# A change to a kernel

A Trainium2 kernel in Tile. Each change is traced through the code before it is run; then its result is given, and at the end why.

## The inputs

From the reference program:

~~~python
D_MODEL = 1024
BATCH = 1
SEQ = 512
DEPTH = 2
GRID_W = 64
CTX_LEN = 256
N_MOD = 9
FFN_HIDDEN = 2816
NORM_EPS = 1e-6
ROPE_THETA = 10000.0
Q_BLOCK = 128
DIFF_HEADS = 4
DIFF_HD = 64
MLA_HEADS = 4
MLA_Q_RANK = 256
MLA_KV_RANK = 128
MLA_NOPE = 128
MLA_ROPE = 64
MLA_V = 128
MLA_SCALE = (MLA_NOPE + MLA_ROPE) ** -0.5
SSD_HEADS = 16
SSD_HD = 64
SSD_INNER = SSD_HEADS * SSD_HD
SSD_GROUPS = 4
SSD_STATE = 128
SSD_CONV = 5
SSD_CHUNK = 128
NA_HEADS = 8
NA_HD = 64
NA_WIN_R = 8
NA_WIN_C = 16
DIFF_W = DIFF_HEADS * 2 * DIFF_HD
MLA_OUT = MLA_HEADS * MLA_V
AB_SIZES = (DIFF_W, DIFF_W, DIFF_W, MLA_Q_RANK, MLA_KV_RANK, MLA_ROPE)
IN_AB = DIFF_W * 3 + MLA_Q_RANK + MLA_KV_RANK + MLA_ROPE
MIX_AB = DIFF_W + MLA_OUT
SSD_CONV_CH = SSD_INNER + 2 * SSD_GROUPS * SSD_STATE
NA_W = NA_HEADS * NA_HD
CD_SIZES = (SSD_INNER, SSD_CONV_CH, 2 * SSD_HEADS, NA_W, NA_W, NA_W)
IN_CD = SSD_INNER + SSD_CONV_CH + 2 * SSD_HEADS + 3 * NA_W
MIX_CD = SSD_INNER + NA_W
~~~

The reference program's inputs, by name, type and shape:

~~~text
x: float32 [1, 512, 1024]
c: float32 [1, 1024]
ctx: float32 [1, 256, 1024]
c_ctx: float32 [1024]
w_mod: float32 [2, 1024, 9216]
b_mod: float32 [2, 9216]
g_ffn1: float32 [2, 1024]
w_ffn1_in: float32 [2, 1024, 5632]
w_ffn1_out: float32 [2, 2816, 1024]
g_mix: float32 [2, 1024]
g_ffn2: float32 [2, 1024]
w_ffn2_in: float32 [2, 1024, 5632]
w_ffn2_out: float32 [2, 2816, 1024]
ab_w_in: float32 [1, 1024, 1984]
ab_lam_q1: float32 [1, 64]
ab_lam_k1: float32 [1, 64]
ab_lam_q2: float32 [1, 64]
ab_lam_k2: float32 [1, 64]
ab_g_subln: float32 [1, 128]
ab_g_q: float32 [1, 256]
ab_w_uq: float32 [1, 256, 768]
ab_g_kv: float32 [1, 128]
ab_w_ukv: float32 [1, 128, 1024]
ab_w_out: float32 [1, 1024, 1024]
cd_w_in: float32 [1, 1024, 4640]
cd_conv_w: float32 [1, 5, 2048]
cd_conv_b: float32 [1, 2048]
cd_dt_bias: float32 [1, 2, 16]
cd_a_log: float32 [1, 2, 16]
cd_d_skip: float32 [1, 2, 16]
cd_g_norm: float32 [1, 1024]
cd_rpb: float32 [1, 8, 15, 31]
cd_w_out: float32 [1, 1536, 1024]
g_final: float32 [1024]
~~~

## The kernel

This version passes the check below. Parts that the changes do not touch are left out, as marked.

~~~python
import math
from contextlib import ExitStack
import numpy as np
import concourse.bass as bass
import concourse.tile as tile
from concourse import mybir
F32 = mybir.dt.float32
F32R = mybir.dt.float32r
BF16 = mybir.dt.bfloat16
AF = mybir.ActivationFunctionType
ALU = mybir.AluOpType
AX = mybir.AxisListType
P = 128
D = 1024
KD = D // P
NX = 512
NC = 256
T = NX + NC
FF = 2816
NFT = FF // P
EPS = 1e-6
GRID_W = 64
SLOT = 776
NU = 38
STREAMS = ((0, 0, NX), (1, NX, NC))
FINE = ((0, 0, 256), (0, 256, 256), (1, NX, NC))
def fine(streams):
    return FINE if len(streams) == 2 else FINE[:2]
class Acc:
    def __init__(self, parts):
        self.parts = parts
    def at(self, m, c0, n):
        for (p0, ap) in self.parts:
            if p0 <= c0 and c0 + n <= p0 + ap.shape[-1]:
                return ap[:m, c0 - p0:c0 - p0 + n]
        raise AssertionError
    def pieces(self, total):
        out = []
        for (p0, ap) in self.parts:
            n = min(ap.shape[-1], total - p0)
            if n > 0:
                out.append((p0, n, ap[:, :n]))
        return out
MLA_SCALE = 192.0 ** -0.5
LAMBDA_INIT = 0.8 - 0.6 * math.exp(0.0)
ROT = [(i + 16) % 32 for i in range(32)]
CONST_COLS = 128 + 256 + 2 + 128
class Hybrid:
    def __init__(self, es, tc, a):
        self.tc, self.nc, self.a = tc, tc.nc, a
        pool = lambda n, b, **k: es.enter_context(tc.tile_pool(name=n, bufs=b, **k))
        self.pc = pool("cst", 1)
        self.pwr = pool("wr", 4)
        self.pwh = pool("wh", 3)
        self.pe = pool("e", 2)
        self.pu = pool("u", NU)
        self.psm = pool("sm", 6)
        self.pps = pool("ps", 2, space=bass.MemoryType.PSUM)
        self.ppb = pool("pb", 4, space=bass.MemoryType.PSUM)
        self.pd = pool("dr", 1, space=bass.MemoryType.DRAM)
        self.bg = []
    def u(self, n=T, dt=F32, name="u"):
        t = self.pu.tile([P, SLOT], dt, tag="u", name=name)
        return t[:, :n]
    def sm(self, n, name, bufs=None, dt=F32):
        k = {} if bufs is None else {"bufs": bufs}
        return self.psm.tile([P, n], dt, tag=f"sm_{name}", name=name, **k)
    def ps(self, name="ps"):
        return self.pps.tile([P, 1024], F32, tag="ps", name=name)
    def pb(self, name="pb"):
        return self.ppb.tile([P, 512], F32, tag="pb", name=name)
    def wraw(self, src):
        n = src.shape[-1]
        r = self.pwr.tile([P, 1024], F32, tag="wr", name="wraw")[:, :n]
        self.nc.sync.dma_start(r, src)
        return r
    def wload(self, src, pool=False):
        nc = self.nc
        n = src.shape[-1]
        r = self.wraw(src)
        H = self.pwh.tile([P, 1024], F32R, tag="wH", name="wH")[:, :n]
        L = self.pwh.tile([P, 1024], F32R, tag="wL", name="wL")[:, :n]
        nc.scalar.copy(H, r)
        (nc.gpsimd if pool else nc.vector).tensor_tensor(L, r, H.bitcast(F32), ALU.subtract)
        return H, L
    def mm3(self, out, l, r, start, stop):
        mm = self.nc.tensor.matmul
        mm(out, l[0], r[0], start=start, stop=False)
        mm(out, l[0], r[1], start=False, stop=False)
        mm(out, l[1], r[0], start=False, stop=stop)
    def acc2(self, name):
        return Acc([(0, self.ps(name))])
    def acc2b(self, name):
        return Acc([(0, self.pb(name)), (NX, self.pb(name))])
    def accs(self, n, name):
        return [self.acc2(name) if i < 2 else self.acc2b(name) for i in range(n)]
    def proj(self, blocks, streams, rhs, nk):
        for (s, c0, n) in streams:
            for k in range(nk):
                for acc, (WH, WL), w0, wk, m in blocks:
                    lo = w0 + wk * k
                    self.mm3(acc.at(m, c0, n), (WH[:, lo:lo + m], WL[:, lo:lo + m]),
                             (rhs[0][k][:, c0:c0 + n], rhs[1][k][:, c0:c0 + n]), k == 0, k == nk - 1)
    def split(self, src, H, L, pool=False):
        nc = self.nc
        nc.scalar.copy(H, src)
        (nc.gpsimd if pool else nc.vector).tensor_tensor(L, src, H.bitcast(F32), ALU.subtract)
    def evac_split(self, src, H, L, scale=None):
        nc = self.nc
        if scale is None:
            nc.scalar.copy(H, src)
            nc.vector.tensor_tensor(L, src, H.bitcast(F32), ALU.subtract)
        else:
            nc.scalar.activation(H, src, AF.Identity, scale=scale)
            nc.vector.scalar_tensor_tensor(L, src, scale, H.bitcast(F32), ALU.mult, ALU.subtract)
    def tick(self, n):
        for _ in range(n):
            if self.bg:
                self.bg.pop(0)()
    def pipeline(self, items):
        active = []
        def step():
            for g in list(reversed(active)):
                try:
                    next(g)
                except StopIteration:
                    active.remove(g)
        for it in items:
            if callable(it):
                it()
            else:
                active.append(it)
                step()
        while active:
            step()
    def load(self):
        nc, a = self.nc, self.a
        c = self.pc
        self.cst = c.tile([P, CONST_COLS], F32, name="cst")
        nc.scalar.dma_start(self.cst, a["consts"])
        self.ident = self.cst[:, 0:128]
        self.tri2 = self.cst[:, 128:384]
        self.sel = self.cst[:, 384:386]
        self.ones = self.cst[:, 386:514]
        self.x = c.tile([P, KD, T], F32, name="x")
        self.bmod = c.tile([P, 2, 9, KD], F32, name="bmod")
        nc.scalar.dma_start(self.bmod, a["bmod"])
        self.gcol = c.tile([P, 7, KD], F32, name="gcol")
        nc.scalar.dma_start(self.gcol, a["gcol"])
        self.neghalf = c.tile([P, 8], F32, name="neghalf")
        nc.gpsimd.memset(self.neghalf, -0.5)
        self.mod = [c.tile([P, 9, KD, 2], F32, name=f"mod{l}") for l in range(2)]
        self.gsc = c.tile([P, 6, KD, 2], F32, name="gsc")
        self.half = c.tile([P, 4, KD, 2], F32, name="half")
    def load_x(self):
        for k in range(KD):
            self.nc.sync.dma_start(self.x[:, k], self.a["xT"][:, k])
    def silu_c(self):
        nc, a = self.nc, self.a
        cc = self.sm(KD * 2, "ccol", 1)
        nc.scalar.dma_start(cc, a["ccol"])
        self.sc = self.pc.tile([P, KD, 32], F32, name="sc")
        nc.gpsimd.memset(self.sc, 0.0)
        nc.scalar.activation(self.sc[:, :, 0:2], cc.rearrange("p (k s) -> p k s", s=2), AF.Silu)
    def silu_rows(self):
        nc, a = self.nc, self.a
        self.cb = []
        for s in range(2):
            row = []
            for h in range(2):
                t = self.u(512, name="cb")
                nc.scalar.dma_start(t, a["crow"][s:s + 1, h * 512:(h + 1) * 512].to_broadcast((P, 512)))
                nc.scalar.activation(t, t, AF.Silu)
                row.append(t)
            self.cb.append(row)
    def mod_first(self, dt):
        nc = self.nc
        acc = self.pb("modacc")
        for hf in range(2):
            r = self.wraw(self.a["wmodA"][dt][:, hf * 1024:(hf + 1) * 1024])
            for i in range(4):
                nc.tensor.matmul(acc[32 * i:32 * i + 32, 0:256], self.sc[:, hf * 4 + i, :], r[:, i * 256:(i + 1) * 256],
                                 start=hf == 0, stop=hf == 1, tile_position=(0, 32 * i))
        s = self.u(256, name="modrow")
        nc.vector.tensor_copy(s, acc[:, 0:256])
        cp = self.pb("modcol")
        for j in range(2):
            nc.tensor.matmul(cp[:, 2 * j:2 * j + 2], s[:, j * 128:(j + 1) * 128], self.sel, start=True, stop=True)
        for j in range(2):
            nc.vector.tensor_scalar(self.mod[0][:, j, dt], cp[:, 2 * j:2 * j + 2], self.bmod[:, 0, j, dt:dt + 1], None, ALU.add)
        self.gscale(0, 0, dt)
    def gscale(self, l, which, dt=None):
        sl = slice(0, KD) if dt is None else slice(dt, dt + 1)
        n = sl.stop - sl.start
        gi = which * 2 + l
        ns = 1 if l == 1 and which == 2 else 2
        self.nc.vector.scalar_tensor_tensor(
            self.gsc[:, gi, sl, :ns], self.mod[l][:, 3 * which + 1, sl, :ns], 1.0,
            self.gcol[:, gi, sl].unsqueeze(2).to_broadcast([P, n, ns]), ALU.add, ALU.mult)
    def half_scale(self, l, which):
        i = l * 2 + which
        ns = 1 if l == 1 and which == 1 else 2
        self.nc.vector.tensor_scalar(self.half[:, i, :, :ns], self.mod[l][:, 2 + 6 * which, :, :ns], 0.5, None, ALU.mult)
    def mod_block(self, l, j, dt, streams):
        nc = self.nc
        src = self.a["wmodT0"][j - 2, dt] if l == 0 else self.a["wmodT1"][j, dt]
        r = self.wraw(src)
        acc = self.sm(4, "modp", 4)
        for s in streams:
            for h in range(2):
                junk = self.u(512, name="junk")
                nc.vector.scalar_tensor_tensor(junk, r[:, h * 512:(h + 1) * 512], 1.0, self.cb[s][h],
                                               ALU.mult, ALU.mult, accum_out=acc[:, 2 * s + h:2 * s + h + 1])
        for s in streams:
            nc.vector.scalar_tensor_tensor(self.mod[l][:, j, dt, s:s + 1], acc[:, 2 * s:2 * s + 1],
                                           self.bmod[:, l, j, dt:dt + 1], acc[:, 2 * s + 1:2 * s + 2], ALU.add, ALU.add)
    def queue_mods(self, l, js):
        self.silu_rows()
        both = lambda j: l == 0 or j < 5
        for j in js:
            for dt in range(KD):
                self.bg.append(lambda l=l, j=j, dt=dt: self.mod_block(l, j, dt, (0, 1) if both(j) else (0,)))
            if j % 3 == 1:
                self.bg.append(lambda l=l, j=j: self.gscale(l, j // 3))
            elif j in (2, 8):
                self.bg.append(lambda l=l, j=j: self.half_scale(l, j // 6))
    def rstd(self, srcs, c0, n, count, eps):
        nc = self.nc
        nt = n // P
        ss = self.pb("ss")
        last = len(srcs) - 1
        for i, src in enumerate(srcs):
            for t in range(nt):
                nc.tensor.matmul(ss[:, 2 * t:2 * t + 2], src[:, c0 + t * P:c0 + (t + 1) * P], self.ones[:, 0:2],
                                 start=i == 0 and (t == 0 or last == 0), stop=i == last and (t == nt - 1 or last == 0))
        v = self.sm(8, "v")[:, :nt]
        nc.vector.tensor_scalar(v, ss[:, 0:2 * nt].rearrange("p (t two) -> p t two", two=2)[:, :, 0],
                                1.0 / count, eps, ALU.mult, ALU.add)
        r = self.sm(8, "r")[:, :nt]
        nc.gpsimd.tensor_tensor(r, v, self.neghalf[:, :nt], ALU.pow)
        return r
    def spread(self, r, n):
        bc = self.pb("bc") if n <= 512 else self.ps("bc")
        for t in range(n // P):
            self.nc.tensor.matmul(bc[:, t * P:(t + 1) * P], r[:, t:t + 1].to_broadcast([P, P]), self.ident, start=True, stop=True)
        return bc[:, :n]
    def norm_begin(self):
        self.acc = self.u(T, name="acc")
        self.sql = self.u(T, name="sql")
    def norm_add(self, k, c0, n):
        nc = self.nc
        x, sl = self.x[:, k, c0:c0 + n], slice(c0, c0 + n)
        if k == 0:
            nc.scalar.activation(self.acc[:, sl], x, AF.Square)
        elif k == KD - 1:
            nc.scalar.activation(self.sql[:, sl], x, AF.Square)
        else:
            sq = self.u(n, name="sq")
            nc.scalar.activation(sq, x, AF.Square)
            nc.vector.tensor_tensor(self.acc[:, sl], self.acc[:, sl], sq, ALU.add)
    def norm_finish(self, l, which, streams, pre=None):
        nc = self.nc
        self.hH = [self.u(T, F32R, "hH") for _ in range(KD)]
        self.hL = [self.u(T, F32R, "hL") for _ in range(KD)]
        gidx, shift_j = 2 * which + l, 3 * which
        for ci, (s, c0, n) in enumerate(fine(streams)):
            bc = self.spread(self.rstd((self.acc, self.sql), c0, n, D, EPS), n)
            late = []
            for k in range(KD):
                if pre is not None and ci == 0:
                    pre(k)
                t = self.u(n, name="nt")
                nc.vector.tensor_tensor(t, self.x[:, k, c0:c0 + n], bc, ALU.mult)
                nc.vector.tensor_scalar(t, t, self.gsc[:, gidx, k, s:s + 1], self.mod[l][:, shift_j, k, s:s + 1], ALU.mult, ALU.add)
                H, L = self.hH[k][:, c0:c0 + n], self.hL[k][:, c0:c0 + n]
                nc.scalar.copy(H, t)
                late.append((L, t, H))
                if k:
                    self.low(*late.pop(0))
            self.low(*late.pop(0))
    def low(self, L, t, H):
        self.nc.vector.tensor_tensor(L, t, H.bitcast(F32), ALU.subtract)
    def resid(self, acc, d, ch, scal, norm):
        s, c0, n = ch
        xs = self.x[:, d, c0:c0 + n]
        self.nc.vector.scalar_tensor_tensor(xs, acc.at(P, c0, n), scal[:, d, s:s + 1], xs, ALU.mult, ALU.add)
        if norm and n == 256 and d >= KD - 3:
            self.norm_add(d, c0, n)
    def out_proj(self, nk, wsrc, rhs, streams, scal, norm):
        if norm:
            self.norm_begin()
        ntail = 3 if norm else 0
        tot = sum(st[2] for st in streams)
        for d in range(KD - ntail):
            w = self.wload(wsrc(d))
            acc = self.acc2("po")
            for st in streams:
                self.proj([(acc, w, 0, P, P)], [st], rhs, nk)
                self.resid(acc, d, st, scal, False)
            if norm:
                self.norm_add(d, 0, tot)
        if norm:
            tail = range(KD - ntail, KD)
            w = [self.wload(wsrc(d)) for d in tail]
            accs = self.accs(ntail, "po")
            for ch in fine(streams):
                for i, d in enumerate(tail):
                    self.proj([(accs[i], w[i], 0, P, P)], [ch], rhs, nk)
                    self.resid(accs[i], d, ch, scal, True)
    def ffn(self, l, which, streams, nticks, norm_after=True):
        nc, a = self.nc, self.a
        win, wout = a[f"win{l}{which}"], a[f"wout{l}{which}"]
        n = sum(s[2] for s in streams)
        f0 = 0
        for gi, nf in enumerate((8, 7, 7)):
            gH, gL = [], []
            pend = {}
            order = [(f0 + j, half) for j in range(nf) for half in range(2)]
            i = 0
            while i < len(order):
                head = gi == 0 and i == 0
                take = order[i:i + (3 if head else 1)]
                i += len(take)
                accs = self.accs(len(take), "pgu")
                blocks = [(acc, self.wload(win[2 * f + half]), 0, P, P) for acc, (f, half) in zip(accs, take)]
                self.proj(blocks, fine(streams) if head else streams, (self.hH, self.hL), KD)
                for acc, (f, half) in zip(accs, take):
                    if half == 0:
                        s = pend[f] = self.u(n, name="sg")
                        for (c0, w, ap) in acc.pieces(n):
                            nc.scalar.activation(s[:, c0:c0 + w], ap, AF.Silu)
                    else:
                        g = pend.pop(f)
                        for (c0, w, ap) in acc.pieces(n):
                            nc.vector.tensor_tensor(g[:, c0:c0 + w], g[:, c0:c0 + w], ap, ALU.mult)
                        H, L = self.u(n, F32R, "gH"), self.u(n, F32R, "gL")
                        self.split(g, H, L, pool=True)
                        gH.append(H)
                        gL.append(L)
                        self.tick(nticks)
            last = gi == 2
            src = lambda d: wout[d][:, f0 * P:(f0 + nf) * P]
            self.out_proj(nf, src, (gH, gL), streams, self.half[:, 2 * l + which], last and norm_after)
            f0 += nf
    def rope(self, acc, dst, scale):
        nc = self.nc
        for (c0, n, ap) in acc.pieces(T):
            nc.scalar.activation(dst[:, c0:c0 + n], ap, AF.Copy, scale=scale)
        rot = self.u(NX, name="rot")
        nc.vector.stream_shuffle(rot, dst[:, :NX], mask=ROT)
        nc.vector.tensor_tensor(rot, rot, self.rsin, ALU.mult)
        nc.vector.tensor_tensor(dst[:, :NX], dst[:, :NX], self.rcos, ALU.mult)
        nc.vector.tensor_tensor(dst[:, :NX], dst[:, :NX], rot, ALU.add)
    def rope_split(self, src, scale, name, put):
        f = self.u(T, name="ropef")
        self.rope(src, f, scale)
        yield
        H, L = self.u(T, F32R, name + "H"), self.u(T, F32R, name + "L")
        self.split(f, H, L)
        put((H, L))
    def softmax_parts(self, ps, cols):
        nc = self.nc
        nm = self.sm(1, "nm")
        nc.vector.tensor_reduce(nm, ps[:, :cols], op=ALU.max, axis=AX.X, negate=True)
        p = self.u(cols, name="p")
        s = self.sm(1, "psum")
        nc.scalar.activation(p, ps[:, :cols], AF.Exp, bias=nm, scale=1.0, accum_out=s)
        r = self.sm(1, "rsum")
        nc.vector.reciprocal(r, s)
        return p, r, s
    def transposes(self, src, n, out):
        for t in range(n):
            self.nc.tensor.transpose(out[:, t * P:(t + 1) * P], src[:, t * P:(t + 1) * P], self.ident)
    def head_values(self, vp, t, out):
        nc = self.nc
        for hd in range(4):
            src = vp[:, hd * P:(hd + 1) * P]
            if (hd + t) % 2:
                nc.vector.tensor_copy(out[hd][:, t], src)
            else:
                nc.scalar.copy(out[hd][:, t], src)
    def key_chunks(self, qt):
        return ((0, NX), (NX, NC)) if qt < 4 else ((NX, NC),)
    def mixer_ab(self):
        nc, a = self.nc, self.a
        h = (self.hH, self.hL)
        rt = self.u(NX, name="rcos")
        nc.sync.dma_start(rt, a["rope"][:, 0])
# ... lines 389 to 392 left out
        small = self.pc.tile([P, 8], F32, name="absmall")
# ... lines 394 to 403 left out
        nlam = self.pc.tile([P, 1], F32, name="nlam")
        nc.vector.scalar_tensor_tensor(nlam, le[:, 1:2], LAMBDA_INIT, le[:, 0:1], ALU.subtract, ALU.subtract)
        def block(i):
            w = self.wload(a["wabqk"][i])
            p = self.acc2("pq")
            self.proj([(p, w, 0, P, P)], STREAMS, h, KD)
            return p
        qk = {}
        def head_block(hd, which, acc=None):
            put = lambda v: qk.__setitem__((hd, which), v)
            acc = block(2 * hd + which) if acc is None else acc
            yield from self.rope_split(acc, 1.0 if which else 0.125, "qk"[which], put)
        cat = [None] * 8
        nc.vector.tensor_scalar(small[:, 4:5], small[:, 0:1], 1.0 - LAMBDA_INIT, None, ALU.mult)
        def to_cat(o, gcol, idx):
            pt = self.ps("pt")
            self.transposes(o, 6, pt)
            H, L = self.u(T, F32R, "catH"), self.u(T, F32R, "catL")
            self.evac_split(pt[:, :T], H, L, gcol)
            cat[idx] = (H, L)
        def turned(p, n):
            at = self.u(n * P, name="at")
            for t0 in range(0, n, 4):
                m = min(4, n - t0)
                pt = self.pb("pt")
                self.transposes(p[:, t0 * P:], m, pt)
                nc.scalar.copy(at[:, t0 * P:(t0 + m) * P], pt[:, :m * P])
            return at
        def pv(at, kts, v, hd):
            po = self.pb("po")
            for i, kt in enumerate(kts):
                nc.tensor.matmul(po[:, :P], at[:, i * P:(i + 1) * P], v[hd][:, kt],
                                 start=i == 0, stop=i == len(kts) - 1)
            return po[:, :P]
        ods, sss = {}, {}
        def diff(hd, qt):
# ... lines 440 to 449 left out
            for c in range(2):
                sc = self.ps("sc")
                rows = slice(64 * c, 64 * c + 64)
                for (c0, w) in self.key_chunks(qt):
                    self.mm3(sc[:, c0 - off:c0 - off + w], (q[0][rows, qs], q[1][rows, qs]),
                             (k[0][rows, c0:c0 + w], k[1][rows, c0:c0 + w]), True, True)
                pr.append(self.softmax_parts(sc, n * P))
            (p0, r0, s0), (p1, r1, _) = pr
# ... lines 458 to 460 left out
            yield
            at = turned(p0, n)
            yield
            po = pv(at, kts, vd, hd)
            nc.vector.tensor_scalar(o[:, qs], po, r0, None, ALU.mult)
            sq = self.sm(P, "sqj", 2)
            nc.scalar.activation(sq, o[:, qs], AF.Square, accum_out=ss[:, qt:qt + 1])
            if qt == 5:
                yield
                v = self.sm(8, "v")[:, :6]
                nc.vector.tensor_scalar(v, ss[:, :6], 1.0 / P, EPS, ALU.mult, ALU.add)
                r = self.sm(8, "r")[:, :6]
                nc.gpsimd.tensor_tensor(r, v, self.neghalf[:, :6], ALU.pow)
# ... lines 474 to 478 left out
        def mla(hd, qt):
# ... lines 480 to 489 left out
            for (c0, w) in self.key_chunks(qt):
                out = sc[:, c0 - off:c0 - off + w]
                self.mm3(out, (qn[0][:, qs], qn[1][:, qs]), (kn[0][:, c0:c0 + w], kn[1][:, c0:c0 + w]), True, False)
                self.mm3(out, (qr[0][rows, qs], qr[1][rows, qs]), (kr[0][rows, c0:c0 + w], kr[1][rows, c0:c0 + w]), False, True)
            p, r, _ = self.softmax_parts(sc, n * P)
            yield
            at = turned(p, n)
            yield
            po = pv(at, kts, lat["v"], hd)
            nc.vector.tensor_scalar(o[:, qs], po, r, None, ALU.mult)
            if qt == 5:
# ... lines 501 to 505 left out
        accs = self.accs(3, "pq")
        self.proj([(acc, self.wload(a["wabqk"][i]), 0, P, P) for i, acc in enumerate(accs)], FINE, h, KD)
        items = [head_block(i // 2, i % 2, acc) for i, acc in enumerate(accs)] + [head_block(1, 1)]
        vd = [self.u(T, name="vh").rearrange("p (t e) -> p t e", e=P) for _ in range(4)]
        def values():
            vp = [self.ps("vp") for _ in range(2)]
            vb = [vp[0][:, 0:512], vp[0][:, 512:1024], vp[1][:, 0:512], vp[1][:, 512:1024], self.pb("vp"), self.pb("vp")]
            for kp in range(4):
                w = self.wload(a["wabv"][kp])
                for kk in range(2):
                    k = 2 * kp + kk
                    for t in range(6):
                        self.mm3(vb[t],
                                 (h[0][k][:, t * P:(t + 1) * P], h[1][k][:, t * P:(t + 1) * P]),
                                 (w[0][:, kk * 512:(kk + 1) * 512], w[1][:, kk * 512:(kk + 1) * 512]),
# ... lines 521 to 527 left out
        spots = [(2, 0), (2, 1), (2, 2), (2, 3), (2, 4), (2, 5), (3, 0), (3, 1), (3, 2), (3, 3), (3, 4)]
        for sp, c in zip(spots, lat_calls, strict=True):
            extra[sp] = c
        for hd in range(4):
# ... lines 532 to 538 left out
        self.pipeline(items)
        self.out_proj(4, half_w(0), half_rhs(0), STREAMS, self.mod[0][:, 5], False)
        self.out_proj(4, half_w(1), half_rhs(1), STREAMS, self.mod[0][:, 5], True)
    def latent(self, block, small, lat):
        nc, a = self.nc, self.a
        raw = []
        def project(i):
            p = block(8 + i)
            if i == 3:
                yield from self.rope_split(p, 1.0, "kr", lambda v: lat.__setitem__("kr", v))
            else:
                f = self.u(T, name="lat")
                nc.scalar.copy(f, p.at(P, 0, T))
                raw.append(f)
        def normed(fs, count, gs, key):
# ... lines 554 to 559 left out
            yield
            r = self.rstd((acc,), 0, T, count, EPS)
            yield
            yield
            bc = self.spread(r, T)
            for f, g in zip(fs, gs):
                nc.vector.scalar_tensor_tensor(f, f, g, bc, ALU.mult, ALU.mult)
            yield
            lat[key] = ([], [])
            for f, g in zip(fs, gs):
                H, L = self.u(T, F32R, "latH"), self.u(T, F32R, "latL")
# ... lines 571 to 573 left out
        def queries(b):
            if b % 3 == 0:
                lat["wq"] = self.wload(a["wuq"][b // 3])
            p = self.acc2("puq")
            self.proj([(p, lat["wq"], (b % 3) * 256, P, P)], STREAMS, lat["cq"], 2)
            if b < 4:
                H, L = self.u(T, F32R, "qnH"), self.u(T, F32R, "qnL")
                self.evac_split(p.at(P, 0, T), H, L, MLA_SCALE)
                lat.setdefault("qn", []).append((H, L))
                yield
            else:
                yield from self.rope_split(p, MLA_SCALE, "qr", lambda v: lat.setdefault("qr", []).append(v))
        def keys(hd):
            if hd == 0:
                lat["w"] = self.wload(a["wukv"])
                lat["kn"] = []
            p = self.acc2("pkn")
            self.proj([(p, lat["w"], hd * P, P, P)], STREAMS, lat["ckv"], 1)
            H, L = self.u(T, F32R, "knH"), self.u(T, F32R, "knL")
            self.evac_split(p.at(P, 0, T), H, L)
            lat["kn"].append((H, L))
            yield
        def values(j):
            ckv, w = lat["ckv"], lat["w"]
            if j == 0:
                lat["v"] = [self.u(T, name="vh").rearrange("p (t e) -> p t e", e=P) for _ in range(4)]
            for t in range(2 * j, 2 * j + 2):
                vp = self.pb("pvm")
                ts = slice(t * P, (t + 1) * P)
                self.mm3(vp, (ckv[0][0][:, ts], ckv[1][0][:, ts]), (w[0][:, 512:1024], w[1][:, 512:1024]), True, True)
                self.head_values(vp, t, lat["v"])
            yield
# ... lines 606 to 611 left out
    def mixer_cd(self):
        nc, a = self.nc, self.a
        h = (self.hH, self.hL)
        convw = self.pc.tile([P, 16, 6], F32, name="convw")
        nc.scalar.dma_start(convw, a["convw"])
        nc.vector.tensor_scalar(convw, convw, 0.5, None, ALU.mult)
        rows = self.pc.tile([P, 3, 32], F32, name="rows")
        nc.scalar.dma_start(rows, a["cdrows"].unsqueeze(0).to_broadcast((P, 3, 32)))
        dsum = self.pc.tile([P, 16], F32, name="dsum")
        nc.vector.tensor_tensor(dsum, rows[:, 2, 0:16], rows[:, 2, 16:32], ALU.add)
        yspill = self.pd.tile([KD, P, NX], F32, name="yspill")
        vspill = self.pd.tile([T, 512], F32, name="vspill")
        csd = self.pd.tile([4, 2, 16, P], F32, name="csd")
# ... lines 625 to 641 left out
        def tcol(t):
            return t * P if t < 4 else 514 + (t - 4) * P
        def tok_transposes(y, name):
            o = self.u(T, name=name)
            for t0, n in ((0, 4), (4, 2)):
                pt = self.pb("ptt")
                for t in range(n):
                    nc.tensor.transpose(pt[:, t * P:(t + 1) * P], y[:, tcol(t0 + t):tcol(t0 + t) + P], self.ident)
                nc.scalar.copy(o[:, t0 * P:(t0 + n) * P], pt[:, :n * P])
            return o
        grp = [{"x": [None, None]} for _ in range(4)]
        def xbc_done(g, kind, p):
            y = conv(p, {"b": 8 + g, "x0": 2 * g, "x1": 2 * g + 1, "c": 12 + g}[kind], NX if kind == "c" else T, kind)
            if kind == "c":
                grp[g]["cT"] = y
                return
            yield
            yield
            o = tok_transposes(y, "tok")
            if kind == "b":
                grp[g]["bT"], grp[g]["b"] = y, o
            else:
                grp[g]["x"][int(kind[1])] = o
        def xbc(g, kind):
            bi = {"b": 8 + g, "x0": 2 * g, "x1": 2 * g + 1, "c": 12 + g}[kind]
            w = self.wload(a["wxbc"][bi])
            p = self.acc2("pxbc")
            self.proj([(p, w, 0, P, P)], STREAMS[:1] if kind == "c" else STREAMS, h, KD)
            yield from xbc_done(g, kind, p)
        def xbc_first(kinds):
            accs = self.accs(3, "pxbc")
            blocks = [(acc, self.wload(a["wxbc"][{"b": 8, "x0": 0, "x1": 1}[kind]]), 0, P, P) for acc, kind in zip(accs, kinds)]
            self.proj(blocks, FINE, h, KD)
            return [xbc_done(0, kind, acc) for kind, acc in zip(kinds, accs)]
# ... lines 676 to 695 left out
        tt = self.pc.tile([P, 192], F32, name="dtv")
        dtt = self.pc.tile([P, 192], F32, name="dtt")
        cs = self.pc.tile([P, 2, 6, 16], F32, name="cs")
        ecs = self.pc.tile([P, 2, 6, 16], F32, name="ecs")
        etot = self.pc.tile([P, 2, 6, 16], F32, name="etot")
        wst = self.pc.tile([P, 2, 6, 16], F32, name="wst")
        ldt = self.pc.tile([P, 192], F32, name="ldt")
# ... lines 703 to 769 left out
        def states(g):
# ... lines 771 to 783 left out
            for i in range(5):
                for dr in range(2):
                    t = seqs[dr][i]
                    pst = self.pb("pst")
                    for b in range(2):
                        nc.tensor.matmul(pst[:, b * P:(b + 1) * P], grp[g]["b"][:, t * P:(t + 1) * P], xws[dr][b][:, t * P:(t + 1) * P],
                                         start=True, stop=True)
                    if i == 0:
                        S = self.u(256, name="S")
                        nc.scalar.copy(S, pst[:, :256])
                    else:
                        S = xcols[4 * dr + ((i - 1) if dr == 0 else (4 - i))]
# ... lines 796 to 801 left out
        def chunk(g, t):
# ... lines 803 to 809 left out
            E = self.pe.tile([P, 1024], F32, tag="E", name="E")
# ... lines 811 to 816 left out
            pg = self.pb("pg")
            nc.tensor.matmul(pg[:, :P], bT[:, ts], cT[:, ts], start=True, stop=True)
            gm3 = self.u(256, name="gm").rearrange("p (d l) -> p d l", d=2)
            nc.vector.tensor_tensor(gm3, pg[:, :P].unsqueeze(1).to_broadcast([P, 2, P]),
                                    self.tri2.rearrange("p (d l) -> p d l", d=2), ALU.mult)
            yield
            for dr in range(2):
                for hh in range(4):
                    e_, hd = E4[:, dr, hh], 4 * g + hh
                    nc.scalar.activation(e_, e_, AF.Relu, scale=-1.0, bias=cs[:, dr, t, hd:hd + 1])
                    nc.scalar.activation(e_, e_, AF.Exp, scale=-1.0, bias=ldd[:, dr, t, hd:hd + 1])
            nc.vector.tensor_tensor(E4, E4, gm3.unsqueeze(2).to_broadcast([P, 2, 4, P]), ALU.mult)
            nc.vector.tensor_tensor(E4[:, 0], E4[:, 0], E4[:, 1], ALU.add)
            yield
            po, py = self.pb("po"), self.pb("py")
            for dr in range(2):
                nc.tensor.matmul(po[:, dr * 256:(dr + 1) * 256], cT[:, ts], xcols[4 * dr + t], start=True, stop=True)
            for hh in range(4):
                nc.tensor.matmul(py[:, hh * 64:(hh + 1) * 64], E4[:, 0, hh], xx[hh // 2][:, t, hh % 2],
                                 start=True, stop=True)
            nc.vector.tensor_tensor(yd[:, :512].rearrange("p (d h q) -> p d h q", d=2, h=4),
                                    po.rearrange("p (d h q) -> p d h q", d=2, h=4),
# ... lines 839 to 848 left out
            v = self.sm(8, "v")[:, :4]
            nc.vector.tensor_scalar(v, ss, 1.0 / 1024, EPS, ALU.mult, ALU.add)
            r = self.sm(8, "r")[:, :4]
            nc.gpsimd.tensor_tensor(r, v, self.neghalf[:, :4], ALU.pow)
# ... lines 853 to 857 left out
            for b in range(2):
# ... lines 859 to 862 left out
                o = self.u(512, name="yT")
                nc.scalar.copy(o, pt)
                nc.sync.dma_start(yspill[2 * g + b], o)
        vgrid = vspill[0:NX].rearrange("(r c w) d -> c r w d", r=8, w=8)
        nqk, nsp, vpc, orow, oT = {}, {}, {}, {}, [None] * 4
        def na_v(half):
            px = self.ps("pvx")
            pc = self.pb("pvc")
            for hf in range(2):
                w = self.wload(a["wnv"][half, hf])
                for kk in range(4):
                    k = hf * 4 + kk
                    for t in range(6):
                        out = px[:, t * 256:(t + 1) * 256] if t < 4 else pc[:, (t - 4) * 256:(t - 3) * 256]
                        self.mm3(out, (h[0][k][:, t * P:(t + 1) * P], h[1][k][:, t * P:(t + 1) * P]),
                                 (w[0][:, kk * 256:(kk + 1) * 256], w[1][:, kk * 256:(kk + 1) * 256]),
                                 k == 0 and t % 2 == 0, k == KD - 1 and t % 2 == 1)
            for j in range(3):
                v = self.u(512, name="vn")
                if j % 2:
                    nc.vector.tensor_copy(v, px[:, 512:1024])
                else:
                    nc.scalar.copy(v, pc if j else px[:, 0:512])
                dst = vspill[j * 256:(j + 1) * 256, half * 256:(half + 1) * 256].rearrange("(t p) d -> p t d", p=P)
                nc.sync.dma_start(dst, v.rearrange("p (t d) -> p t d", t=2))
            yield
        def na_load(half):
            cols = slice(half * 256, (half + 1) * 256)
            for grp3 in ((0, 2, 1), (3, 5, 4), (6, 8, 9)):
                v = self.u(T, name="vt")
                for i, cb in enumerate(grp3):
                    dst = v[:, i * 256:(i + 1) * 256]
                    if cb < 7:
# ... lines 896 to 901 left out
        def na_proj(i):
            n = T if i % 2 else NX
            w = self.wload(a["wnqk"][i])
            acc = self.acc2("pn")
            self.proj([(acc, w, 0, P, P)], STREAMS if n > NX else STREAMS[:1], h, KD)
            p = acc.parts[0][1]
            f = self.u(n, name="nf")
            nc.scalar.activation(f[:, 0:NX].rearrange("p (c r w) -> p c r w", c=8, w=8),
                                 p[:, 0:NX].rearrange("p (r c w) -> p c r w", r=8, w=8), AF.Copy, scale=1.0 if i % 2 else 0.125)
            if n > NX:
                nc.scalar.copy(f[:, NX:T], p[:, NX:T])
            nqk[i] = f
            yield
        def na_split(i):
            f = nqk.pop(i)
            n = T if i % 2 else NX
            H, L = self.u(n, F32R, "nH"), self.u(n, F32R, "nL")
            self.split(f, H, L)
            nsp[i] = (H, L)
            if i % 2:
                hp = i // 2
                nsp[("b", hp)] = [self.u(T, name="rpb") for _ in range(2)]
                for e_ in range(2):
                    nc.sync.dma_start(nsp[("b", hp)][e_], a["rpb"][2 * hp + e_])
            yield
# ... lines 927 to 929 left out
        def na_unit(hp, gq):
            q, k, bias = nsp[2 * hp], nsp[2 * hp + 1], nsp[("b", hp)]
            sc = self.ps("nsc")
            sc2 = sc.rearrange("p (e k) -> p e k", e=2)
            qs = slice(gq * P, (gq + 1) * P)
            for e_ in range(2):
                rows_ = slice(64 * e_, 64 * e_ + 64)
                l = (q[0][rows_, qs], q[1][rows_, qs])
                ks = slice(kstart[gq], kstart[gq] + 256)
                self.mm3(sc2[:, e_, 0:256], l, (k[0][rows_, ks], k[1][rows_, ks]), True, True)
                self.mm3(sc2[:, e_, 256:512], l, (k[0][rows_, NX:T], k[1][rows_, NX:T]), True, True)
                nc.vector.tensor_tensor(sc2[:, e_, 0:256], sc2[:, e_, 0:256], bias[e_][:, pat[gq] * 256:pat[gq] * 256 + 256], ALU.add)
            nm = self.sm(2, "nnm", 4)
            nc.vector.tensor_reduce(nm, sc2, op=ALU.max, axis=AX.X, negate=True)
            s = self.sm(2, "nsum", 4)
            ps = []
            for e_ in range(2):
                p = self.u(512, name="np")
                nc.scalar.activation(p, sc2[:, e_], AF.Exp, bias=nm[:, e_:e_ + 1], scale=1.0, accum_out=s[:, e_:e_ + 1])
                ps.append(p)
            r = self.sm(2, "nrs", 4)
# ... lines 951 to 953 left out
            for e_ in range(2):
                pt = self.pb("npt")
                self.transposes(ps[e_], 4, pt)
                at = self.u(512, name="nat")
                if e_:
                    nc.vector.tensor_copy(at, pt)
                else:
                    nc.scalar.copy(at, pt)
                ats.append(at)
            yield
            if gq == 0:
# ... lines 965 to 979 left out
            H, L = self.u(NX, F32R, "oH"), self.u(NX, F32R, "oL")
            pp = pto.rearrange("p (c r w) -> p r c w", r=8, w=8)
            nat = lambda ap: ap.rearrange("p (r c w) -> p r c w", r=8, w=8)
            nc.scalar.copy(nat(H), pp)
            nc.vector.tensor_tensor(nat(L), pp, nat(H).bitcast(F32), ALU.subtract)
            oT[hp] = (H, L)
# ... lines 986 to 1000 left out
        for hp in range(4):
            for gq in range(4):
                items.append(na_unit(hp, gq))
                if hp < 3 and gq in (1, 2):
                    items.append(na_split(2 * hp + 1 + gq))
        self.pipeline(items)
        ysT = []
        for b in range(KD):
            f = self.u(NX, name="yld")
            nc.sync.dma_start(f, yspill[b])
            H, L = self.u(NX, F32R, "yH"), self.u(NX, F32R, "yL")
            self.split(f, H, L)
            ysT.append((H, L))
        hl = lambda v: ([c[0] for c in v], [c[1] for c in v])
        self.out_proj(8, lambda d: a["wcdo1"][d], hl(ysT), STREAMS[:1], self.mod[1][:, 5], False)
        self.out_proj(4, lambda d: a["wcdo2"][d], hl(oT), STREAMS[:1], self.mod[1][:, 5], True)
    def final(self, out):
        nc = self.nc
        for (s, c0, n) in FINE[:2]:
            bc = self.spread(self.rstd((self.acc, self.sql), c0, n, D, EPS), n)
            for k in range(KD):
                o = self.u(n, name="fin")
                nc.vector.scalar_tensor_tensor(o, self.x[:, k, c0:c0 + n], self.gcol[:, 6, k:k + 1], bc, ALU.mult, ALU.mult)
                nc.sync.dma_start(out[:, k, c0:c0 + n], o)
    def run(self, out):
        self.load()
        self.silu_c()
        self.load_x()
        self.norm_begin()
        for k in range(KD):
            self.norm_add(k, 0, T)
        self.norm_finish(0, 0, STREAMS, pre=self.mod_first)
        self.queue_mods(0, range(2, 9))
        self.ffn(0, 0, STREAMS, 3)
        self.tick(1000)
        self.norm_finish(0, 1, STREAMS)
        self.mixer_ab()
        self.norm_finish(0, 2, STREAMS)
        self.queue_mods(1, range(0, 5))
        self.ffn(0, 1, STREAMS, 2)
        self.tick(1000)
        self.norm_finish(1, 0, STREAMS)
        self.queue_mods(1, range(5, 9))
        self.ffn(1, 0, STREAMS, 2)
        self.tick(1000)
        self.norm_finish(1, 1, STREAMS)
        self.mixer_cd()
        self.norm_finish(1, 2, STREAMS[:1])
        self.ffn(1, 1, STREAMS[:1], 0)
        self.final(out)
def _consts():
    c = np.zeros((P, CONST_COLS), np.float32)
    c[:, 0:128] = np.eye(P)
    i = np.arange(P)
    c[:, 128:256] = i[:, None] <= i[None, :]
    c[:, 256:384] = i[:, None] >= i[None, :]
    for g in range(4):
        for s in range(2):
            c[32 * g + s, 384 + s] = 1.0
    c[:, 386:514] = 1.0
    return c
def _rope():
    t = np.arange(NX)
    row = (t // GRID_W).astype(np.float32)
    col = (t % GRID_W).astype(np.float32)
    nf = 16
    freqs = (np.float32(10000.0) ** (-np.arange(nf, dtype=np.float32) / np.float32(nf))).astype(np.float32)
    ar, ac = row[:, None] * freqs, col[:, None] * freqs
    ang = np.concatenate([ar, ar, ac, ac], axis=-1).astype(np.float32)
    cos, sin = np.cos(ang), np.sin(ang)
    sign = np.where((np.arange(64) % 32) < 16, -1.0, 1.0).astype(np.float32)
    tab = np.stack([cos.T, (sin * sign).T], axis=1)
    return np.ascontiguousarray(np.concatenate([tab, tab], axis=0).astype(np.float32))
def _rpb_index():
# ... lines 1075 to 1081 left out
    for g, b0 in ((0, 0), (1, 1), (3, 4)):
        qcol = (16 * g + ql)[:, None]
        kcol = (8 * b0 + kb * 8 + kc8)[None]
        lo = np.clip(qcol - 8, 0, GRID_W - 16)
        ok = (kcol >= lo) & (kcol < lo + 16)
        ins.append(ok)
        dcs.append(np.where(ok, kcol - qcol + 15, 31))
    dc = np.stack(dcs, 1)
    return np.broadcast_to(dr[:, None], dc.shape), dc
def _layout(i):
# ... lines 1092 to 1108 left out
    for l in range(2):
        for which, nm in enumerate(("ffn1", "ffn2")):
            wi, wo = i[f"w_{nm}_in"][l], i[f"w_{nm}_out"][l]
            o[f"win{l}{which}"] = f(wi.reshape(KD, P, 2, NFT, P).transpose(3, 2, 1, 0, 4).reshape(2 * NFT, P, D))
            o[f"wout{l}{which}"] = f(wo.reshape(NFT, P, KD, P).transpose(2, 1, 0, 3).reshape(KD, P, FF))
    colblk = lambda w: f(w.reshape(KD, P, -1, P).transpose(2, 1, 0, 3).reshape(-1, P, D))
    pairblk = lambda w: f(w.reshape(4, 2, P, 512).transpose(0, 2, 1, 3).reshape(4, P, D))
# ... lines 1116 to 1147 left out
def hybrid_kernel(tc, args, out):
    with ExitStack() as es:
        Hybrid(es, tc, args).run(out)
def kernel(**inputs):
# ... lines 1152 to 1156 left out
    for name, v in arrays.items():
        feed[f"in_{name}"] = v
        args[name] = nc.dram_tensor(f"in_{name}", v.shape, mybir.dt.from_np(v.dtype), kind="ExternalInput").ap()
    out = nc.dram_tensor("out_y", (P, KD, NX), F32, kind="ExternalOutput").ap()
# ... lines 1161 to 1166 left out
~~~

## The check

Each version is built for the chip and then run in the instruction-level simulator with its race detector on. The run must end, and the outputs must be finite and agree with the reference within bounds. A version can fail by a data race, a semaphore race, a deadlock, NaN or inf, wrong values, a read of memory that it has not written, or a refusal by the build. The simulator fills memory that was never written with NaN and refuses most reads of bytes that still belong to an earlier tile. Tile gives a tile its slot at its first write; tiles of one tag take their slots in the order in which the code first writes them, while other ready work may be reordered; a deadlock over slots is found when the kernel is built.

## Change 1, to the kernel above

~~~diff
--- before.py
+++ after.py
@@ -94,6 +94,13 @@
         return Acc([(0, self.pb(name)), (NX, self.pb(name))])
     def accs(self, n, name):
         return [self.acc2(name) if i < 2 else self.acc2b(name) for i in range(n)]
+    def proj_k(self, blocks, streams, rhs, nk):
+        for k in range(nk):
+            for acc, (WH, WL), w0, wk, m in blocks:
+                lo = w0 + wk * k
+                for (s, c0, n) in streams:
+                    self.mm3(acc.at(m, c0, n), (WH[:, lo:lo + m], WL[:, lo:lo + m]),
+                             (rhs[0][k][:, c0:c0 + n], rhs[1][k][:, c0:c0 + n]), k == 0, k == nk - 1)
     def proj(self, blocks, streams, rhs, nk):
         for (s, c0, n) in streams:
             for k in range(nk):
@@ -258,17 +265,15 @@
             sq = self.u(n, name="sq")
             nc.scalar.activation(sq, x, AF.Square)
             nc.vector.tensor_tensor(self.acc[:, sl], self.acc[:, sl], sq, ALU.add)
-    def norm_finish(self, l, which, streams, pre=None):
+    def norm_finish(self, l, which, streams):
         nc = self.nc
         self.hH = [self.u(T, F32R, "hH") for _ in range(KD)]
         self.hL = [self.u(T, F32R, "hL") for _ in range(KD)]
         gidx, shift_j = 2 * which + l, 3 * which
-        for ci, (s, c0, n) in enumerate(fine(streams)):
+        for (s, c0, n) in fine(streams):
             bc = self.spread(self.rstd((self.acc, self.sql), c0, n, D, EPS), n)
             late = []
             for k in range(KD):
-                if pre is not None and ci == 0:
-                    pre(k)
                 t = self.u(n, name="nt")
                 nc.vector.tensor_tensor(t, self.x[:, k, c0:c0 + n], bc, ALU.mult)
                 nc.vector.tensor_scalar(t, t, self.gsc[:, gidx, k, s:s + 1], self.mod[l][:, shift_j, k, s:s + 1], ALU.mult, ALU.add)
@@ -278,6 +283,20 @@
                 if k:
                     self.low(*late.pop(0))
             self.low(*late.pop(0))
+    def norm_first(self):
+        nc = self.nc
+        self.hH = [self.u(T, F32R, "hH") for _ in range(KD)]
+        self.hL = [self.u(T, F32R, "hL") for _ in range(KD)]
+        bc = self.spread(self.rstd((self.acc, self.sql), 0, T, D, EPS), T)
+        for k in range(KD):
+            self.mod_first(k)
+            t, f = self.u(T, name="nt"), self.u(T, name="nt")
+            nc.vector.tensor_tensor(t, self.x[:, k], bc, ALU.mult)
+            for (s, c0, n) in STREAMS:
+                nc.scalar.activation(f[:, c0:c0 + n], t[:, c0:c0 + n], AF.Identity,
+                                     bias=self.mod[0][:, 0, k, s:s + 1], scale=self.gsc[:, 0, k, s:s + 1])
+            nc.scalar.copy(self.hH[k], f)
+            self.low(self.hL[k], f, self.hH[k])
     def low(self, L, t, H):
         self.nc.vector.tensor_tensor(L, t, H.bitcast(F32), ALU.subtract)
     def resid(self, acc, d, ch, scal, norm):
@@ -323,7 +342,10 @@
                 i += len(take)
                 accs = self.accs(len(take), "pgu")
                 blocks = [(acc, self.wload(win[2 * f + half]), 0, P, P) for acc, (f, half) in zip(accs, take)]
-                self.proj(blocks, fine(streams) if head else streams, (self.hH, self.hL), KD)
+                if head and l + which == 0:
+                    self.proj_k(blocks, streams, (self.hH, self.hL), KD)
+                else:
+                    self.proj(blocks, fine(streams) if head else streams, (self.hH, self.hL), KD)
                 for acc, (f, half) in zip(accs, take):
                     if half == 0:
                         s = pend[f] = self.u(n, name="sg")
@@ -1029,9 +1051,9 @@
         self.norm_begin()
         for k in range(KD):
             self.norm_add(k, 0, T)
-        self.norm_finish(0, 0, STREAMS, pre=self.mod_first)
+        self.norm_first()
         self.queue_mods(0, range(2, 9))
-        self.ffn(0, 0, STREAMS, 3)
+        self.ffn(0, 0, STREAMS, 1)
         self.tick(1000)
         self.norm_finish(0, 1, STREAMS)
         self.mixer_ab()
~~~

### Trace

1. The diff, hunk by hunk.
 - `proj_k` is added. It is `proj` with k outermost and the streams innermost, and it touches the PSUM accumulators and the `hH`/`hL` tiles.
 - `norm_finish` loses `pre` and its `pre(k)` call.
 - `norm_first` is added. It makes 16 `hH`/`hL` tiles, one 768-wide `bc` in tag `ps`, calls `mod_first(k)`, and makes two `u` tiles per k. ScalarE applies scale and shift.
 - In `ffn`, the head of the first call (`l + which == 0`) uses `proj_k` with `streams` in place of `fine(streams)`.
 - In `run`, `norm_first()` replaces the call with `pre`, and `self.ffn(0, 0, STREAMS, 3)` becomes `self.ffn(0, 0, STREAMS, 1)`.

2. `proj_k` accumulation. Do two open groups share a bank? With three blocks, `accs` gives two `acc2` tiles of 1024 fp32 and one `acc2b` of two `pb` tiles.
 - Stream 0 writes columns 0:512 and stream 1 writes 512:768.
 - In a `ps` tile these are bytes 0:2048 and 2048:3072, hence two banks. In `acc2b` they are two separate tiles.
 - So six groups are open in six banks. The Trainium skill's PSUM page says a `first_mm` matmul clears the bits of the one 2 KiB bank it writes.
 - At k=0 each bank gets one start. At k=3 all matmuls have start False and stop False. At k=7 the last of each `mm3` stops.
 - The widths are 512 and 256, within the limit of 512. This closes on `acc.at(m, c0, n)` with those offsets.

3. PSUM slots. `ps` has 2 slots of two banks and `pb` has 4 of one bank: 8 banks. `norm_first` holds one `ps` tile (`bc`), `ss` briefly, and `modacc` plus `modcol` for each k. The head then needs both `ps` slots and two `pb` slots. `bc` is last read by the multiply at k=7, which waits on nothing from the head, so its slot comes free.

4. `rstd` over 768 columns: `nt = 6`, and `ss` uses columns 0:12. The sources are two, so `last = 1`, start is set only at i=0, t=0, and stop at i=1, t=5. The first matmul clears the bits for the bank, later columns find clear bits and overwrite, and i=1 adds. `v` and `r` are 8 wide with 6 used, and `neghalf` is 8 wide. `spread` with n=768 takes `self.ps("bc")`. Its six 128-column outputs do not cross the bank boundary at column 512. These close.

5. `norm_first`, k=0, 3 and 7: who writes the scale and the shift?
 - `mod_first(k)` writes `self.mod[0][:, j, dt]` for j=0 and 1, then `self.gscale(0, 0, dt)` writes `gsc[:, 0, dt]` for both streams.
 - The ACTIVATE reads `self.mod[0][:, 0, k, s:s + 1]` and `self.gsc[:, 0, k, s:s + 1]`, with k equal to dt, afterwards in program order. Both are [P, 1] operands in SBUF.
 - The formula `scale * in + bias` on x·rstd matches the former multiply and add.
 - `f` is covered by 0:512 and 512:768 before `nc.scalar.copy(self.hH[k], f)`, and `low` then reads f and `hH[k]`.
 - `t` and `f` are separate `u` calls, so they are separate tiles. The VectorE multiply has one PSUM input, `bc`. This closes.

6. `u` slots in `norm_first`: `acc`, `sql`, up to 16 halves, and rotating `modrow`, `t`, `f`. That is at most about 24 with two iterations in flight, against 38. Then `silu_rows` takes 4. At the end of group 0 of `ffn` the count is 16 for h, 4 for `cb`, 14 for earlier gH/gL, then `sg`, H and L: 37. `junk` takes the 38th, and each junk is free once its own instruction ends. Later junk tiles reuse it, so no cycle over slots appears.

7. Ticks. What do fewer ticks move? The queue from `queue_mods(0, range(2, 9))` starts with j=2. The inner loop appends eight `mod_block(0, 2, dt)` entries, dt 0 to 7. Since `j % 3 == 1` is false for 2, `elif j in (2, 8)` then appends `half_scale(0, 0)` as the ninth entry. Next come eight entries for j=3, then eight for j=4 and `gscale(0, 1)`, and so on: 56 blocks and 4 others, 60 entries.

8. Running `ffn(0, 0, STREAMS, 1)`, group 0, nf=8.
 - `order` has 16 entries. The head takes (0,0), (0,1), (1,0).
 - `self.tick(nticks)` is inside the `half == 1` branch, so it runs once per f.
 - At f=0 it pops `mod_block(0, 2, 0)`; at f=3, `mod_block(0, 2, 3)`; at f=7, the eighth entry, `mod_block(0, 2, 7)`.
 - Eight pops in all, and `half_scale(0, 0)` is still at the front of `bg`.
 - With 3 ticks, 24 entries had gone by this point, the ninth among them.

9. Does anything read `half` now? After group 0, `self.out_proj(nf, src, (gH, gL), streams, self.half[:, 2 * l + which], last and norm_after)` runs with index 0 and `norm` False.
 - At d=0 `resid` issues `scalar_tensor_tensor(xs, acc.at(P, c0, n), scal[:, d, s:s + 1], xs, ...)`, reading `half[:, 0, 0, 0:1]`, and then stream 1's element. The same holds for d=1 to 7.
 - `out_proj` contains no `tick`, so nothing is popped between.
 - The next pop is at f=8, in group 1, after all of these reads.

10. Could `half` have been written elsewhere? `load` only allocates it: `self.half = c.tile([P, 4, KD, 2], F32, name="half")`. The printed memsets go to `neghalf` and `sc`. The only printed writer is `half_scale`, whose printed callers sit in the queue. Index 0 is written only by `half_scale(0, 0)`.
 - Can the scheduler reorder the later write in front? The read comes first in program order, so the later write is a write after read and must follow it.
 - The scalar operand is therefore memory that nothing has written, on every schedule.

11. The remaining tick consumers. Groups 1 and 2 add 14 pops, 22 in all, and `self.tick(1000)` empties the rest before `norm_finish(0, 1, STREAMS)`, so `gsc` for which=1 is in time. Groups 1 and 2 of `ffn(0, 0)` read `half` after its write, but `x` has already been updated from the unwritten scale. The calls of `norm_finish` no longer pass `pre`, so that removal closes.

12. Forecast. The restructured norm and `proj_k` hold up on banks, slots and writers. The fault is the tick count: eight pops against the nine needed before the first `out_proj`. It is certain and comes early. Its first form is a read of `half` before any write. The NaN fill reaching `x` would be the consequence of that read, so it ranks behind.

Verdict before the run: it reads memory that it has not written, or goes out of bounds (chance of passing: 3 in 100).

### Result

The version read memory that it had not written, or went out of bounds.

~~~text
RuntimeError: Attempt to read data for sbuf tensor half_93 (id: 14) accessed memory that's uninitialized
~~~

## Trying a fix

Steps 8 and 9 found this fault. `half_93` in the message is the tile `half` of `load`. With `nticks` 1, group 0 pops eight entries and `half_scale(0, 0)` is the ninth. A repair needs nine pops before the first `out_proj`; 2 is the smallest count giving that.

~~~diff
--- before.py
+++ after.py
@@ -1054,5 +1054,5 @@
         self.norm_first()
         self.queue_mods(0, range(2, 9))
-        self.ffn(0, 0, STREAMS, 1)
+        self.ffn(0, 0, STREAMS, 2)
         self.tick(1000)
         self.norm_finish(0, 1, STREAMS)
~~~

Two pops per f give 16 in group 0, so `half_scale(0, 0)` is popped at f=4, ahead of the first `out_proj`. All 22 ticks pop 44 of the 60 entries and `self.tick(1000)` takes the other 16. The count of `u` slots stays at 37 plus one rotating `junk`, as with 3 ticks. What remains is a second fault in `norm_first` or `proj_k` that the first one hid; their banks, slots and writers were traced and hold, so that weighs little. Chance of passing: 93 in 100.

The patched version passed the check.

The patched version makes 16 pops before the first `out_proj`, so its pass bears out that the read is sound once `half_scale(0, 0)` has been popped ahead of it; that nine pops are enough follows from the count and was not run. The pass shows no second fault. The patched version was not run on a chip. The patch cures the fault by writing the scale before its read. It gives up half of the cut in ticks, 2 per f where the change wanted 1. Another place to mend is a single extra `self.tick(1)` between `queue_mods` and `ffn`, which no run tested.

## Why change 1 failed

The rule comes from the code: each `tick(1)` pops one queued closure, and `out_proj` reads whatever the scale tile holds at that point of the program. A closure still in the queue has not yet issued its write. Before the change, three pops per f reached the ninth entry at f=2, well ahead of the read after f=7.

On a chip the values would likely be wrong too: the scalar would be whatever bytes SBUF held, multiplied by the projection and added to `x` (inferred, not run).

The trace in hindsight. The forecast was right. Steps 7 to 10 decided it, and they hold when recounted: 56 blocks plus 4 others make 60 entries, group 0 makes 8 pops, and the three groups make 22. Step 6 also recounts, 16 + 4 + 14 + 3 being 37.

The result confirms step 10, that nothing wrote `half` before the read. The patched version still calls `norm_first` and `proj_k` as the change wrote them, so its pass supports steps 2 to 6 as far as the simulator reaches.

To carry over. When a change lowers how many queued closures run per step, count the closures up to the one that writes each later operand and compare that with the pops made before its first read.
